# A change to a kernel

A Trainium2 kernel in Tile. Each change is traced through the code before it is run; then its result is given, and at the end why.

## The inputs

From the reference program:

~~~python
D_MODEL = 1024
BATCH = 1
SEQ = 256
DEPTH = 2
N_META = 16
D_MIX = D_MODEL
ATTN_WIDTH = D_MIX // 2
CONV_CH = D_MIX - ATTN_WIDTH
N_ATTN_HEADS = 4
V_HEAD_DIM = ATTN_WIDTH // N_ATTN_HEADS
HEAD_DIM = V_HEAD_DIM // 2
QK_WIDTH = N_ATTN_HEADS * 2 * HEAD_DIM
IN_WIDTH = 2 * QK_WIDTH + ATTN_WIDTH + 2 * CONV_CH
CONV_WIDTH = 31
D_FF = -(-8 * D_MODEL // (3 * 256)) * 256
ROPE_THETA = 10000.0
Q_BLOCK = 128
NORM_EPS = 1e-5
DEPTH_2 = 1
GDN_HEADS = 8
GDN_DK = 128
GDN_DV = 128
GDN_CONV = 4
GDN_CHUNK = 64
DIL_PATTERN = ((128, 1), (512, 4), (2048, 16))
DIL_HEADS_PER_GROUP = 4
DIL_HD = 128
DIL_BLOCK = 128
N_EXPERTS = 64
TOP_K = 8
N_GROUPS = 8
TOPK_GROUPS = 4
D_EXPERT = 256
D_SHARED = 256
ROUTE_SCALE = 2.5
MOE_TOKEN_BLOCK = 512
EPS = 1e-6
GDN_QK_W = GDN_HEADS * GDN_DK
GDN_V_W = GDN_HEADS * GDN_DV
N_DIL_GROUPS = len(DIL_PATTERN)
DIL_HEADS = N_DIL_GROUPS * DIL_HEADS_PER_GROUP
DIL_W = DIL_HEADS * DIL_HD
DIL_OUT_W = DIL_HEADS_PER_GROUP * DIL_HD
def setup_inputs(seed=0):
    out = dict(first_inputs(seed))
    for name, value in second_inputs(seed + 1).items():
        if name != "x":
            out[name + "_2"] = value
    return out
def setup_inputs(seed=0):
    import zlib
    import numpy as np
    out = dict(_drawn_inputs(seed))
    spreads = {}
    factors = {'gdn_norm_g_2': 3.454, 'dil_q_norm_g_2': 6.506, 'dil_k_norm_g_2': 4.086}
    for name, (base, spread) in spreads.items():
        noise = np.random.default_rng([zlib.crc32(name.encode()), seed]).standard_normal(out[name].shape)
        drawn = base * np.exp(spread * noise) if base else spread * noise
        out[name] = __import__('jax').numpy.asarray(drawn.astype(out[name].dtype))
    for name, factor in factors.items():
        out[name] = (out[name] * factor).astype(out[name].dtype)
    return out
~~~

## The kernel

This version passes the check below. Parts that the changes do not touch are left out, as marked.

~~~python
import math
from contextlib import ExitStack
import numpy as np
import concourse.bass as bass
import concourse.tile as tile
from concourse import mybir
from concourse._compat import with_exitstack
F32 = mybir.dt.float32
F32R = mybir.dt.float32r
I32 = mybir.dt.int32
AF = mybir.ActivationFunctionType
OP = mybir.AluOpType
NM, S, D = 16, 256, 1024
T = NM + S
QT = ((0, 16), (16, 128), (144, 128))
KC = D // 128
DFF = 2816
NF = DFF // 128
CW = 31
NEG = -1e30
PRI = 200
FIRST = 2000
LAM0 = [0.8 - 0.6 * math.exp(-0.3 * l) for l in range(2)]
EARLY = 1500
TAPS = ((0, 31),)
GQ, GK, GV, GZ, GB, DQ, DK, DV, GA, GBB = 0, 1024, 2048, 3072, 4096, 4112, 5648, 7184, 8720, 9744
BIG = 1e6
GROUPS = ((4, 64), (4, 64), (8, 32), (2, 128), (8, 32), (2, 128), (8, 32), (2, 128), (4, 64), (4, 64), (4, 64), (4, 64), (2, 128), (8, 32))
RANK = {128: 4, 64: 12, 32: 32}
CAP = np.array([64] * 4 + [128] * 8 + [64] * 20 + [32] * 32)
RING = ("xa",) * 3 + ("raw",) * 3 + ("hi",) * 3 + ("lo",) * 3 + ("xb",) * 3 + ("xc",)
SHG = 5
HG = 4
def blobs():
# ... lines 35 to 49 left out
    ang = np.tile(pos[None, :] * inv[:, None], (4, 1)).astype(f)
# ... lines 51 to 63 left out
    c3["tri8"] = np.tile((np.arange(8)[None, :] < np.arange(8)[:, None]).reshape(1, 64), (128, 1))
    c3["slot"] = np.tile(np.arange(128)[None, :] + 1 - BIG, (128, 1))
    e = np.arange(64)
    key = 63 - e + np.where(e < 4, (4 - e) * 1e5, 0)
    c3["key"] = np.tile(key[None, :], (128, 1))
# ... lines 69 to 78 left out
BLOBS = blobs()
def dap(src, off, dims):
    return bass.AP(tensor=src.tensor, offset=src.offset + off, ap=dims)
def body(tc, I, out, dbg=None, stages=("b1", "mix", "moe")):
    ctx = ExitStack()
    with ctx:
        K(ctx, tc, I, out, dbg or {}).run(stages)
class K:
    def __init__(s, ctx, tc, I, out, dbg):
        s.ctx, s.tc, s.nc, s.I, s.out, s.dbg = ctx, tc, tc.nc, I, out, dbg
# ... lines 89 to 91 left out
        s.V, s.A, s.PE, s.G, s.SP = nc.vector, nc.scalar, nc.tensor, nc.gpsimd, nc.sync
        s.cp = ctx.enter_context(tc.tile_pool(name="cp", bufs=1))
        s.wp = ctx.enter_context(tc.tile_pool(name="wp", bufs=1))
        s.hp = ctx.enter_context(tc.tile_pool(name="hp", bufs=1))
        s.bp_ = ctx.enter_context(ExitStack())
        s.bp = s.bp_.enter_context(tc.tile_pool(name="bp", bufs=1, reuse_waits="tile"))
        s.pp_ = ctx.enter_context(ExitStack())
        s.pp = s.pp_.enter_context(tc.tile_pool(name="pp", bufs=1, space=bass.MemoryType.PSUM))
    def big(s, i, dt=F32, shape=(6144,)):
        return s.bp.tile([128, *shape], dt, name="big" + "ab"[i])
    def mm(s):
        return s.pm() if s.late else s.pp.tile([128, 512], F32, name="mm", bufs=3)
    def ax(s):
        return s.pm() if s.late else s.pp.tile([128, 512], F32, name="ax", bufs=3)
    def dx(s):
        return s.pp.tile([128, 512], F32, name="dx", bufs=2)
    def consts(s, pool, i):
        arr, off = BLOBS[i]
        t = pool.tile([128, arr.shape[1]], F32, name=f"blob{i}")
        s.SP.dma_start(t, s.I[f"blob{i}"])
        return {k: t[:, o:o + n] for k, (o, n) in off.items()}
    def weights(s, src, r0, nk, c0, split=True, ld=None):
        with s.tc.high_priority(offset=PRI):
            ld = ld or src.ap[-2][0]
            raw = s.wp.tile([128, 8, 256], F32, name="raw", bufs=s.nraw)
            s.SP.dma_start(raw[:, :nk], dap(src, r0 * ld + c0, [[ld, 128], [128 * ld, nk], [1, 256]]))
            if not split:
                return raw
            hi = s.wp.tile([128, 8, 256], F32R, name="hi", bufs=s.nhi)
            lo = s.wp.tile([128, 8, 256], F32R, name="lo", bufs=s.nhi)
            h2 = (nk + 1) // 2
            for a, b in ((0, h2), (h2, nk)):
                s.A.copy(hi[:, a:b], raw[:, a:b])
                s.V.tensor_tensor(lo[:, a:b], raw[:, a:b], hi[:, a:b].bitcast(F32), op=OP.subtract)
            return hi, lo
    def mm3(s, ps, w, k, c, x, kx, t0, n, start, stop):
        a, b = w[0][:, k, c:c + 128], w[1][:, k, c:c + 128]
        xh, xl = x[0][:, kx, t0:t0 + n], x[1][:, kx, t0:t0 + n]
        s.PE.matmul(ps[:, :n], a, xh, start=start, stop=False)
        s.PE.matmul(ps[:, :n], a, xl, start=False, stop=False)
        s.PE.matmul(ps[:, :n], b, xh, start=False, stop=stop)
    def block2(s, wb, x, t0, n):
        ps = [s.mm(), s.mm()]
        tot, i = sum(nk for _, nk, _ in wb), 0
        for w, nk, k0 in wb:
            for k in range(nk):
                for p, c in zip(ps, (0, 128)):
                    s.mm3(p, w, k, c, x, k0 + k, t0, n, i == 0, i == tot - 1)
                i += 1
        return ps
    def tok2(s, w, x):
        ps = [s.mm(), s.mm()]
        for k in range(KC):
            for i, p in enumerate(ps):
                sl = slice(128 * i, 128 * i + 128)
                xh, xl = x[0][:, k, sl], x[1][:, k, sl]
                s.PE.matmul(p[:, :256], xh, w[0][:, k], start=(k == 0), stop=False)
                s.PE.matmul(p[:, :256], xh, w[1][:, k], start=False, stop=False)
                s.PE.matmul(p[:, :256], xl, w[0][:, k], start=False, stop=(k == KC - 1))
        return ps
    def rsqrt(s, out, in_, eps, scale):
        s.A.activation(out, in_, AF.Sqrt, bias=eps[:out.shape[0]], scale=scale)
        s.V.reciprocal(out, out)
    def columns(s, pool, to, names, eng, **kw):
        n = sum(r for _, r in names)
        pv = pool.tile([128, 128], F32, name="pv_" + names[0][0], **kw)
        po, o = {}, 0
        for nme, r in names:
            eng.dma_start(pv[o:o + r, :], dap(s.I[nme], 0, [[128, r], [1, 128]]))
            po[nme] = o
            o += r
        t = s.ax()
        s.PE.transpose(t[:, :n], pv[:n], s.C["ident"][:n, :n])
        pc = to.tile([128, n], F32, name="pc_" + names[0][0])
        s.V.tensor_copy(pc, t[:, :n])
        return {nme: pc[:, po[nme]:po[nme] + r] for nme, r in names}
    def run(s, stages):
        s.moe_next = "moe" in stages
        tc, cp, V = s.tc, s.cp, s.V
        with tc.high_priority(offset=FIRST):
            s.C = s.consts(cp, 0)
        s.eps5 = cp.tile([128, 1], F32, name="eps5")
        V.memset(s.eps5, 1e-5)
        s.eps6 = cp.tile([128, 1], F32, name="eps6")
        V.memset(s.eps6, 1e-6)
        if "b1" in stages:
            with tc.tile_pool(name="ap1", bufs=1) as s.ap:
                s.first_block()
        elif "mix" in stages:
            s.h = s.hp.tile([128, KC, T], F32, name="h", bufs=2)
# ... lines 182 to 184 left out
        if "mix" in stages:
            with tc.tile_pool(name="ap2", bufs=1, reuse_waits="tile") as s.ap:
                s.mixer()
        elif "moe" in stages:
            s.mod = cp.tile([128, 6, KC], F32, name="mod")
            s.SP.dma_start(s.mod, s.I["mod_in"])
            s.gf = cp.tile([128, KC], F32, name="gf")
            s.SP.dma_start(s.gf, s.I["gf_in"])
            s.xm = s.hp.tile([128, KC, T], F32, name="xm", tag="h", bufs=2)[:, :, :S]
            s.SP.dma_start(s.xm, s.I["xm_in"])
            with tc.tile_pool(name="ap2", bufs=1, reuse_waits="tile") as s.ap:
# ... lines 196 to 199 left out
        if "moe" in stages:
# ... lines 201 to 203 left out
            s.xp = s.ctx.enter_context(tc.tile_pool(name="xp", bufs=1, reuse_waits="tile"))
            s.pp = s.ctx.enter_context(tc.tile_pool(name="pq", bufs=1, space=bass.MemoryType.PSUM, reuse_waits="tile"))
            s.ap = s.ctx.enter_context(tc.tile_pool(name="ap3", bufs=1, reuse_waits="tile"))
            s.moe()
    def norm_in(s, h, g, t0, n):
        ap, A, V = s.ap, s.A, s.V
        xh = ap.tile([128, KC, T], F32R, name="xh")
        xl = ap.tile([128, KC, T], F32R, name="xl")
        ss = s.ax()
        sl = slice(t0, t0 + n)
        for k in range(KC):
# ... lines 215 to 217 left out
            sq = ap.tile([128, T], F32, name="sq", bufs=3)
            A.activation(sq[:, :n], h[:, k, sl], AF.Square)
            s.PE.matmul(ss[:, :n], s.C["ones"], sq[:, :n], start=(k == 0), stop=(k == KC - 1))
        r = ap.tile([128, T], F32, name="rstd", bufs=2)
        s.rsqrt(r[:, sl], ss[:, :n], s.eps5, 1.0 / D)
        return (xh, xl), r
    def first_params(s):
        I, V, A, PE, ap, ident = s.I, s.V, s.A, s.PE, s.ap, s.C["ident"]
        cwr = ap.tile([124, 2, 128], F32, name="cwr", tag="at", bufs=4)
        for l in range(2):
            s.G.dma_start(cwr[:, l, :], dap(I["conv_w"], l * CW * 512, [[128, 124], [1, 128]]))
        cw = ap.tile([128, 2, 124], F32, name="cw")
# ... lines 230 to 233 left out
        lamv = ap.tile([128, 4, 2, 64], F32, name="lamv", tag="vf", bufs=2)
        for i, nme in enumerate(("lam_q1", "lam_k1", "lam_q2", "lam_k2")):
            s.G.dma_start(lamv[:, i], dap(I[nme], 0, [[0, 128], [64, 2], [1, 64]]))
        lsum = ap.tile([128, 2, 2], F32, name="lsum")
        lscr = ap.tile([128, 64], F32, name="lscr")
# ... lines 239 to 243 left out
        nlam = ap.tile([128, 2], F32, name="nlam")
        V.tensor_tensor(nlam, lsum[:, 1], lsum[:, 0], op=OP.subtract)
        for l in range(2):
            V.tensor_scalar(nlam[:, l:l + 1], nlam[:, l:l + 1], -LAM0[l], None, op0=OP.add)
        return cw, nlam
    def first_block(s):
        nc, I, V, A, PE, SP, ap, cp = s.nc, s.I, s.V, s.A, s.PE, s.SP, s.ap, s.cp
        C, ident = dict(s.C), s.C["ident"]
        xin = s.big(0, F32, (2, D))
        xm = s.big(1, F32, (D,))[:NM]
        with s.tc.high_priority(offset=FIRST):
            for o in range(0, D, D // 2):
                SP.dma_start(xin[:, :, o:o + D // 2], dap(I["x"], o, [[D, 128], [128 * D, 2], [1, D // 2]]))
            SP.dma_start(xm, I["meta_tokens"])
            P = s.columns(ap, ap, (("norm1_g", 16),), SP, tag="scr", bufs=3)
        h = s.hp.tile([128, KC, T], F32, name="h", bufs=2)
        for k in range(KC):
            p = s.ax()
            ks = slice(k * 128, (k + 1) * 128)
            PE.transpose(p[:, 0:NM], xm[:, ks], ident[:NM, :NM])
            for i in range(2):
                PE.transpose(p[:, NM + i * 128:NM + (i + 1) * 128], xin[:, i, ks], ident)
            V.tensor_copy(h[:, k], p[:, :T])
        s.scr, s.row = dict(tag="scr", bufs=3), dict(tag="qraw", bufs=2)
        for l in range(2):
            w_in = I["w_in"][l]
            tq = NM if l else 0
            nq = T - tq
            x, r = s.norm_in(h, P["norm1_g"][:, 8 * l:8 * l + 8], 0, T)
            if l == 0:
                C.update(s.consts(ap, 1))
                P.update(s.columns(ap, ap, (("norm2_g", 16), ("b_glu", 16), ("conv_b", 8), ("conv_ln_g", 8), ("conv_ln_b", 8),
                                            ("subln_g", 2)), s.G, tag="scr", bufs=3))
                subg = ap.tile([128, 2], F32, name="subg")
                hbg = ap.tile([128, 2, 4], F32, name="hbg")
                hlg = ap.tile([128, 8], F32, name="hlg")
                hlb = ap.tile([128, 8], F32, name="hlb")
# ... lines 281 to 286 left out
                s.ada()
            s1 = s.big(0, F32, (NF * T,))
            s2 = s.big(1, F32, (NF * T,))
            def sub(t, o, a):
                return t[:, o:o + a * T].rearrange("p (a b) -> p a b", a=a)
            nz = 4 * (CW - 1 + T)
            z = s1[:, :nz].rearrange("p (a b) -> p a b", a=4)
            acc = sub(s1, nz, 4)
            cat = sub(s2, 0, KC)
            V.memset(z[:, :, :CW - 1], 0.0)
            for b in range(2):
# ... lines 298 to 301 left out
                for j in range(2):
                    c = 2 * b + j
                    a1 = ap.tile([128, T], F32, name="a1", bufs=2)
                    g1 = ap.tile([128, T], F32, name="g1", bufs=2)
                    V.tensor_tensor(a1, pa[j][:, :T], r, op=OP.mult)
                    V.tensor_tensor(g1, pg[j][:, :T], r, op=OP.mult)
                    A.activation(g1, g1, AF.Tanh, bias=hbg[:, l, c:c + 1], scale=0.5)
                    A.activation(a1, a1, AF.Identity, bias=P["b_glu"][:, 8 * l + c:8 * l + c + 1])
                    V.scalar_tensor_tensor(z[:, c, CW - 1:], g1, 1.0, a1, op0=OP.add, op1=OP.mult)
            crs, srs, mub = (s1[:, nz + i * T:nz + (i + 1) * T] for i in (12, 13, 14))
            V.tensor_tensor(crs, C["cos"], r, op=OP.mult)
            V.tensor_tensor(srs, C["sin"], r, op=OP.mult)
            qk = []
            for i, (t0, n) in enumerate(((tq, nq), (0, T))):
                dst = sub(s1, nz + (4 + 4 * i) * T, 4)
                qk.append(dst)
                sl = slice(t0, t0 + n)
                for b in range(2):
                    w = s.weights(w_in, 0, 8, 512 * i + 256 * b)
                    for j, p in enumerate(s.block2([(w, 8, 0)], x, t0, n)):
                        raw = ap.tile([128, T], F32, name="qraw", bufs=2)
# ... lines 323 to 331 left out
            for b in range(2):
                w = s.weights(w_in, 0, 8, 1024 + 256 * b)
                pvv = s.block2([(w, 8, 0)], x, 0, T)
                vf = ap.tile([128, 2, T], F32, name="vf", bufs=2)
# ... lines 336 to 342 left out
            for i, (q0, n) in enumerate(QT):
# ... lines 344 to 347 left out
                o_sb = ap.tile([128, 512], F32, name="osb", bufs=2)
                ss = ap.tile([128, 4], F32, name="oss", bufs=2)
                for hd in range(4):
                    st = ap.tile([128, 8], F32, name="st", bufs=8)
                    pr = ap.tile([128, 2, T], F32, name="pr", bufs=6)
# ... lines 353 to 368 left out
                    at = ap.tile([128, 3, 128], F32, name="at", bufs=4)
# ... lines 370 to 382 left out
                    scr = ap.tile([128, 128], F32, name="scr", bufs=3)
                    A.activation(scr[:n], po[:n, :128], AF.Square, accum_out=ss[:n, hd:hd + 1])
                rs = ap.tile([128, 4], F32, name="ors", bufs=2)
# ... lines 386 to 394 left out
            for c, n in s.taps:
                p = s.dx()
                for j in range(n):
                    dg = ap.tile([128, 128], F32, name="dg", bufs=4)
# ... lines 399 to 416 left out
            var = s.ax()
            A.activation(mub[:, :nq], mu[:, :nq], AF.Copy, scale=1.0 / 512)
            for c in range(4):
                V.tensor_tensor(acc[:, c, :nq], acc[:, c, :nq], mub[:, :nq], op=OP.subtract)
                sq = ap.tile([128, T], F32, name="sq", bufs=3)
                A.activation(sq[:, :nq], acc[:, c, :nq], AF.Square)
                PE.matmul(var[:, :nq], C["ones"], sq[:, :nq], start=(c == 0), stop=(c == 3))
            sd = ap.tile([128, T], F32, name="sd")
            s.rsqrt(sd[:, :nq], var[:, :nq], s.eps5, 1.0 / 512)
            for c in range(4):
                i = 4 * l + c
                V.tensor_tensor(acc[:, c, :nq], acc[:, c, :nq], sd[:, :nq], op=OP.mult)
                th = ap.tile([128, T], F32, name="sq", bufs=3)
                A.activation(th[:, :nq], acc[:, c, :nq], AF.Tanh, bias=hlb[:, i:i + 1], scale=hlg[:, i:i + 1])
                A.activation(acc[:, c, :nq], acc[:, c, :nq], AF.Identity, bias=P["conv_ln_b"][:, i:i + 1],
                             scale=P["conv_ln_g"][:, i:i + 1])
                V.scalar_tensor_tensor(acc[:, c, :nq], th[:, :nq], 1.0, acc[:, c, :nq], op0=OP.add, op1=OP.mult)
                V.tensor_scalar(cat[:, 4 + c, tq:], acc[:, c, :nq], 0.5, None, op0=OP.mult)
            h1 = s.hp.tile([128, KC, T], F32, name="h", bufs=2)
            for b in range(2):
# ... lines 437 to 444 left out
                for j in range(4):
                    V.tensor_tensor(h1[:, 4 * b + j, tq:], ps[j][:, :nq], h[:, 4 * b + j, tq:], op=OP.add)
            x, r = s.norm_in(h1, P["norm2_g"][:, 8 * l:8 * l + 8], tq, nq)
            fh = s.big(0, F32R, (NF, T))
            fl = s.big(1, F32R, (NF, T))
            for b in range(NF // 2):
# ... lines 451 to 454 left out
                for j in range(2):
                    f = 2 * b + j
                    g1 = ap.tile([128, T], F32, name="g1", bufs=2)
                    u1 = ap.tile([128, T], F32, name="a1", bufs=2)
# ... lines 459 to 462 left out
                    A.copy(fh[:, f, tq:], u1[:, :nq])
                    V.tensor_tensor(fl[:, f, tq:], u1[:, :nq], fh[:, f, tq:].bitcast(F32), op=OP.subtract)
            h = s.hp.tile([128, KC, T], F32, name="h", bufs=2)
            for b in range(4):
                ws = [(s.weights(I["w_down"][l], k0 * 128, nk, 256 * b), nk, k0) for k0, nk in ((0, 8), (8, 8), (16, 6))]
                for j, p in enumerate(s.block2(ws, (fh, fl), tq, nq)):
                    V.tensor_tensor(h[:, 2 * b + j, tq:], p[:, :nq], h1[:, 2 * b + j, tq:], op=OP.add)
        s.h = h
    def ada(s):
        I, V, A, ap = s.I, s.V, s.A, s.ap
        s.P2 = s.columns(ap, s.cp, (("b_ada_2", 48), ("c_2", 8), ("g_mix_2", 8), ("g_ffn_2", 8), ("final_g", 8),
                              ("gdn_norm_g_2", 1), ("dil_q_norm_g_2", 1), ("dil_k_norm_g_2", 1)), s.G, **s.scr)
        s.cs = s.cp.tile([128, KC], F32, name="cs")
        A.activation(s.cs, s.P2["c_2"], AF.Silu)
        s.sel = s.cp.tile([128, 1], F32, name="sel")
        V.memset(s.sel, 1.0 / 32)
        s.mod = s.cp.tile([128, 6, KC], F32, name="mod")
        s.nada = 0
    def ada_parts(s, n):
        V, A, PE, ap = s.V, s.A, s.PE, s.ap
        mod = s.mod.rearrange("p a b -> p (a b)")
        for i in range(s.nada, s.nada + n):
            w = s.weights(s.I["w_ada_2"][0], 0, 8, 256 * i, False)
            p = s.dx()
            for k in range(KC):
                q = 32 * (k % 4)
                PE.matmul(p[q:q + 32, :256], s.cs[:, k:k + 1].to_broadcast([128, 32]), w[:, k],
                          start=(k < 4), stop=(k >= 4))
            row = ap.tile([128, 256], F32, name="adarow", **s.row)
            A.copy(row, p[:, :256])
            for j in range(2):
                PE.matmul(p[:, 256 + j:257 + j], row[:, 128 * j:128 * j + 128], s.sel, start=True, stop=True)
            V.tensor_tensor(mod[:, 2 * i:2 * i + 2], p[:, 256:258], s.P2["b_ada_2"][:, 2 * i:2 * i + 2], op=OP.add)
        s.nada += n
    def mixer(s):
        nc, I, V, A, PE, SP, ap, cp = s.nc, s.I, s.V, s.A, s.PE, s.SP, s.ap, s.cp
        s.C2 = s.consts(ap, 2)
        C, C2, ident = s.C, s.C2, s.C["ident"]
        if not hasattr(s, "mod"):
            s.scr = s.row = dict(tag="sc", bufs=6)
            s.ada()
            s.ada_parts(24)
        P, mod, h = s.P2, s.mod, s.h
        w_in = I["w_in_2"][0]
        hs = slice(NM, T)
        gm = cp.tile([128, KC], F32, name="gm")
        V.scalar_tensor_tensor(gm, mod[:, 1], 1.0, P["g_mix_2"], op0=OP.add, op1=OP.mult)
        V.tensor_tensor(gm, gm, P["final_g"], op=OP.mult)
        gf = cp.tile([128, KC], F32, name="gf")
        V.scalar_tensor_tensor(gf, mod[:, 4], 1.0, P["g_ffn_2"], op0=OP.add, op1=OP.mult)
        s1, s2 = s.ax(), s.ax()
        for k in range(KC):
            a = ap.tile([128, S], F32, name="nsq", tag="sc", bufs=6)
            A.activation(a, h[:, k, hs], AF.Square)
            PE.matmul(s1[:, :S], C["ones"], a, start=(k == 0), stop=(k == KC - 1))
            b = ap.tile([128, S], F32, name="nsq", tag="sc", bufs=6)
            A.activation(b, h[:, k, hs], AF.Square, scale=P["final_g"][:, k:k + 1])
            PE.matmul(s2[:, :S], C["ones"], b, start=(k == 0), stop=(k == KC - 1))
        r1 = ap.tile([128, S], F32, name="r1", tag="Xp")
        s.rsqrt(r1, s1[:, :S], s.eps5, 1.0 / D)
        r2 = ap.tile([128, S], F32, name="r2", tag="Yp")
        V.tensor_tensor(r2, s2[:, :S], r1, op=OP.mult)
        V.tensor_tensor(r2, r2, r1, op=OP.mult)
        s.rsqrt(r2, r2, s.eps6, 1.0 / D)
        V.tensor_tensor(r2, r2, r1, op=OP.mult)
        xh = ap.tile([128, KC, S], F32R, name="hh")
        xl = ap.tile([128, KC, S], F32R, name="hl")
        x = (xh, xl)
        for k in range(KC):
            t = ap.tile([128, S], F32, name="nt", tag="sc", bufs=6)
            V.tensor_tensor(t, h[:, k, hs], r2, op=OP.mult)
            A.activation(xh[:, k], t, AF.Identity, bias=mod[:, 0, k:k + 1], scale=gm[:, k:k + 1])
            V.tensor_scalar(t, t, gm[:, k:k + 1], mod[:, 0, k:k + 1], op0=OP.mult, op1=OP.add)
            V.tensor_tensor(xl[:, k], t, xh[:, k].bitcast(F32), op=OP.subtract)
        x2 = s.hp.tile([128, KC, T], F32, name="x2", tag="h", bufs=2)[:, :, :S]
        for k in range(KC):
            V.scalar_tensor_tensor(x2[:, k], h[:, k, hs], P["final_g"][:, k:k + 1], r1, op0=OP.mult, op1=OP.mult)
        if "x2" in s.dbg:
            SP.dma_start(s.dbg["x2"], x2)
        ypre = s.hp.tile([128, KC, T], F32, name="ypre", tag="h", bufs=2)[:, :, :S]
        s.b0, s.b1 = s.big(0), s.big(1)
        s.gdn_scalars(x, w_in)
        ybf = ap.tile([128, 4, S], F32, name="ybf")
# ... lines 546 to 552 left out
        yb = (ap.tile([128, 4, S], F32R, name="ybh", tag="vb"), ap.tile([128, 4, S], F32R, name="ybl", tag="o_t"))
        A.copy(yb[0], ybf)
        V.tensor_tensor(yb[1], ybf, yb[0].bitcast(F32), op=OP.subtract)
        late = s.big(1, F32R, (3, 8, S))
        ya = (late[:, 0], late[:, 1])
        for b in range(4):
            w = s.weights(w_in, 0, 8, GZ + 256 * b)
            for j, p in enumerate(s.block2([(w, 8, 0)], x, 0, S)):
                hd = 2 * b + j
                z = ap.tile([128, S], F32, name="zs", tag="sc", bufs=6)
                A.activation(z, p[:, :S], AF.Silu)
                V.tensor_tensor(ypre[:, hd], ypre[:, hd], z, op=OP.mult)
                A.copy(ya[0][:, hd], ypre[:, hd])
                V.tensor_tensor(ya[1][:, hd], ypre[:, hd], ya[0][:, hd].bitcast(F32), op=OP.subtract)
        mh = late[:, 2]
        ml = ap.tile([128, KC, S], F32R, name="ml", tag="kvf")
        for b in range(4):
            sg = []
            for c0 in (GA, GBB):
                w = s.weights(w_in, 0, 8, c0 + 256 * b)
                for p in s.block2([(w, 8, 0)], x, 0, S):
                    g = ap.tile([128, S], F32, name="gate", tag="sc", bufs=6)
# ... lines 575 to 590 left out
        xm = s.hp.tile([128, KC, T], F32, name="xm", tag="h", bufs=2)[:, :, :S]
# ... lines 592 to 603 left out
    def gdn_scalars(s, x, w_in):
        I, V, A, PE, ap = s.I, s.V, s.A, s.PE, s.ap
        raw = ap.tile([128, KC, 16], F32, name="wba", tag="sc", bufs=6)
        hi = ap.tile([128, KC, 16], F32R, name="wbah", tag="sc", bufs=6)
        lo = ap.tile([128, KC, 16], F32R, name="wbal", tag="sc", bufs=6)
# ... lines 609 to 611 left out
        V.tensor_tensor(lo, raw, hi.bitcast(F32), op=OP.subtract)
# ... lines 613 to 616 left out
        ba = ap.tile([16, S], F32, name="ba_f", tag="sc", bufs=6)
# ... lines 618 to 622 left out
        par = ap.tile([128, 2, 8], F32, name="gpar")
        for i, n in enumerate(("gdn_a_log_2", "gdn_dt_bias_2")):
            s.G.dma_start(par[:, i], dap(I[n], 0, [[0, 128], [1, 8]]))
        def tl(n):
            return ap.tile([128, 2, 8], F32, name=n)
        beta, g, e, u = tl("beta"), tl("g"), tl("g_e"), tl("g_u")
        A.activation(beta, t3[:, :, 0:8], AF.Exp, scale=-1.0)
        V.tensor_scalar(beta, beta, 1.0, None, op0=OP.add)
# ... lines 631 to 634 left out
        V.tensor_scalar(g, g, 0.0, None, op0=OP.max)
        V.tensor_scalar(u, e, 1.0, None, op0=OP.add)
        V.scalar_tensor_tensor(e, u, -1.0, e, op0=OP.add, op1=OP.subtract)
        V.tensor_tensor(g, g, e, op=OP.subtract)
        A.activation(u, u, AF.Ln)
        V.tensor_tensor(g, g, u, op=OP.add)
# ... lines 641 to 652 left out
        cwr = ap.tile([96, 128], F32, name="gcwr", tag="sc", bufs=6)
# ... lines 654 to 656 left out
        s.gcw = ap.tile([128, 96], F32, name="gcw")
        V.tensor_copy(s.gcw, t[:, :96])
    def gdn(s, x, w_in, grp, ypre):
        nc, I, V, A, PE, ap = s.nc, s.I, s.V, s.A, s.PE, s.ap
        C, C2, ident = s.C, s.C2, s.C["ident"]
        h0 = grp * HG
        NU = 2 * HG
        hsl = slice(h0, h0 + HG)
        gs = s.gs
        def per(t, c):
            return t[:, c, hsl, None].to_broadcast([128, HG, 128])
        qkb = s.b1[:, :2048].rearrange("p (a b c d) -> p a b c d", a=HG, b=2, c=2)
        kvf = ap.tile([128, 2, HG, S], F32, name="kvf")
        kf, vf = kvf[:, 0], kvf[:, 1]
        rq = ap.tile([128, 2, HG], F32, name="rq", bufs=2)
        rk = ap.tile([128, 2, HG], F32, name="rk", bufs=2)
        pq = s.ax()
        for kind, c0 in enumerate((GK, GV, GQ)):
            for b in range(HG // 2):
                w = s.weights(w_in, 0, 8, c0 + 128 * h0 + 256 * b)
                for j, p in enumerate(s.block2([(w, 8, 0)], x, 0, S)):
                    hd = 2 * b + j
                    ct = (c0 // 128) + h0 + hd
                    acc = ap.tile([128, S], F32, name="cacc", tag="sc", bufs=6)
# ... lines 681 to 685 left out
                    if kind == 2:
                        A.activation(qkb[:, hd, :, 0, :], acc.rearrange("p (a b) -> p a b", a=2), AF.Silu)
                        sq = ap.tile([128, S], F32, name="nsq", tag="sc", bufs=6)
# ... lines 689 to 696 left out
        vb = ap.tile([128, 2, HG, 128], F32, name="vb")
        for c in range(2):
# ... lines 699 to 702 left out
            for hd in range(HG):
                scr = ap.tile([128, 128], F32, name="scr", bufs=3)
# ... lines 705 to 721 left out
        AQ = s.b1[:, 4096:].rearrange("p (a b c) -> p a b c", a=NU, b=2)
        for c in range(2):
            dt = ap.tile([128, HG, 128], F32, name="DT", tag="wT")
# ... lines 725 to 738 left out
        X = ap.tile([128, NU, 32], F32, name="Xp")
        Yp = ap.tile([128, NU, 32], F32, name="Yp")
        eye = C2["eye32"]
        def v3(p, n=32):
            return p[:, :NU * n].rearrange("p (a b) -> p a b", b=n)
        for lev in (1, 2, 4, 8, 16):
# ... lines 745 to 750 left out
            U = ap.tile([128, NU, 32], F32, name="Ulev", bufs=2)
# ... lines 752 to 762 left out
        inv = ap.tile([128, NU, 192], F32, name="inv", tag="kvf")
        G = s.G
# ... lines 765 to 770 left out
        U = ap.tile([128, NU, 32], F32, name="Ulev", bufs=2)
# ... lines 772 to 793 left out
        U2 = ap.tile([128, NU, 64], F32, name="U64", tag="u1")
# ... lines 795 to 800 left out
        def b3(p):
            return p.rearrange("p (a b) -> p a b", b=128)
        u1 = ap.tile([128, HG, 128], F32, name="u1")
# ... lines 804 to 807 left out
        st = ap.tile([128, HG, 128], F32, name="Sst")
# ... lines 809 to 812 left out
        o = ap.tile([128, 2, HG, 128], F32, name="o_t")
# ... lines 814 to 817 left out
        wT = ap.tile([128, HG, 128], F32, name="wT", tag="wT")
# ... lines 819 to 821 left out
        A.activation(wT, b3(p), AF.Copy, scale=-1.0)
# ... lines 823 to 826 left out
        vn = ap.tile([128, HG, 128], F32, name="vn", tag="u1")
# ... lines 828 to 838 left out
        so = ap.tile([128, 2, HG], F32, name="so", bufs=2)
        for c in range(2):
            for hd in range(HG):
                scr = ap.tile([128, 128], F32, name="scr", bufs=3)
                A.activation(scr, o[:, c, hd], AF.Square, scale=rq[:, c, hd:hd + 1], accum_out=so[:, c, hd:hd + 1])
        s.rsqrt(so, so, s.eps6, 1.0 / 128)
        V.tensor_tensor(so, so, rq, op=OP.mult)
# ... lines 846 to 851 left out
    def dilated(s, x, w_in, pair, yb):
        nc, I, V, A, PE, ap = s.nc, s.I, s.V, s.A, s.PE, s.ap
        C2, ident = s.C2, s.C["ident"]
        gg = ap.tile([128, 1], F32, name="dgg")
        V.tensor_scalar(gg, s.P2["dil_q_norm_g_2"], s.P2["dil_k_norm_g_2"], 128 ** -0.5, op0=OP.mult, op1=OP.mult)
        qf, kf, vt = (s.b0[:, 1536 * i:1536 * i + 1536].rearrange("p (a b c) -> p a b c", a=3, b=2) for i in range(3))
        for kind, (c0, dst) in enumerate(((DK, kf), (DQ, qf), (DV, None))):
            for g in range(3):
                w = s.weights(w_in, 0, 8, c0 + 512 * g + 256 * pair)
                for i, p in enumerate(s.tok2(w, x)):
# ... lines 862 to 864 left out
                    ss = ap.tile([128, 2], F32, name="dss", bufs=3)
                    tk = ap.tile([128, 2, 128], F32, name="dtk", bufs=2)
                    p3 = p[:, :256].rearrange("p (a b) -> p a b", a=2)
                    for j in range(2):
                        scr = ap.tile([128, 128], F32, name="dscr")
# ... lines 870 to 877 left out
        yt = ap.tile([128, 2, 2, 128], F32, name="dyt")
        for j in range(2):
            for i in range(2):
                nk = 128 * (i + 1)
                pr = s.b0[:, 4608 + 768 * i:5376 + 768 * i]
                st = ap.tile([128, 4], F32, name="dst", bufs=3)
# ... lines 884 to 901 left out
                pT = ap.tile([128, 768], F32, name="dpT", tag="dpT", bufs=1)
# ... lines 903 to 920 left out
    def score_begin(s):
        ap, PE = s.ap, s.PE
        s.C3 = s.consts(s.cp, 3)
        s.wr = [ap.tile([128, 4, 64], F32, name="wr", tag="sc", bufs=6) for _ in range(2)]
        for i, w in enumerate(s.wr):
            s.SP.dma_start(w, dap(s.I["w_router_2"], 512 * 64 * i, [[64, 128], [128 * 64, 4], [1, 64]]))
        s.rb = s.cp.tile([128, 64], F32, name="rb")
# ... lines 928 to 932 left out
        s.br = s.cp.tile([128, 64], F32, name="br")
        s.A.copy(s.br, p[:, :64])
        s.lg, s.sst, s.ss = (s.dx(), s.dx()), (s.ax(), s.ax()), s.ax()
    def score_tile(s, xm, k):
        ap, A, PE = s.ap, s.A, s.PE
        sq = ap.tile([128, S], F32, name="msq", tag="sc", bufs=6)
        A.activation(sq, xm[:, k], AF.Square)
        PE.matmul(s.ss[:, :S], s.C["ones"], sq, start=(k == 0), stop=(k == KC - 1))
        for i, p in enumerate(s.sst):
            PE.matmul(p[:, 0:1], sq[:, 128 * i:128 * i + 128], s.C["ones"][:, 0:1], start=(k == 0), stop=(k == KC - 1))
        xg = ap.tile([128, S], F32, name="xg", tag="sc", bufs=6)
        A.activation(xg, xm[:, k], AF.Copy, scale=s.gf[:, k:k + 1])
        for i, p in enumerate(s.lg):
            PE.matmul(p[:, :64], xg[:, 128 * i:128 * i + 128], s.wr[k // 4][:, k % 4], start=(k == 0),
                      stop=(k == KC - 1))
    def scores(s):
        V, A, PE = s.V, s.A, s.PE
        rt = s.cp.tile([128, 2], F32, name="rt")
        for i in range(2):
            A.activation(rt[:, i:i + 1], s.sst[i][:, 0:1], AF.Sqrt, bias=s.eps6, scale=1.0 / D)
        V.reciprocal(rt, rt)
        s.sc = s.cp.tile([128, 2, 64], F32, name="scores")
        for i in range(2):
            V.scalar_tensor_tensor(s.sc[:, i], s.lg[i][:, :64], rt[:, i:i + 1], s.br, op0=OP.mult, op1=OP.add)
        A.activation(s.sc, s.sc, AF.Exp, scale=-1.0)
    def score_end(s):
        ap, V, A, PE, mod = s.ap, s.V, s.A, s.PE, s.mod
        with s.tc.high_priority(offset=PRI):
            s.scores()
        r = ap.tile([128, S], F32, name="mr", tag="sc", bufs=6)
        s.rsqrt(r, s.ss[:, :S], s.eps6, 1.0 / D)
        s.h2 = s.hp.tile([128, KC, T], F32, name="h2", tag="h", bufs=2)[:, :, :S]
        for k in range(KC):
            t = ap.tile([128, S], F32, name="msq", tag="sc", bufs=6)
            V.tensor_tensor(t, s.xm[:, k], r, op=OP.mult)
            A.activation(s.h2[:, k], t, AF.Identity, bias=mod[:, 3, k:k + 1], scale=s.gf[:, k:k + 1])
    def pm(s):
        return s.pp.tile([128, 512], F32, name="pm", bufs=4)
    def accbank(s, i):
        return s.pp.tile([128, 512], F32, name=f"acc{i}")
    def early(s):
        s.nearly = getattr(s, "nearly", -1) + 1
        return s.accbank(s.nearly % 4)
    def moe(s):
        nc, I, V, A, PE, SP, ap, cp, tc = s.nc, s.I, s.V, s.A, s.PE, s.SP, s.ap, s.cp, s.tc
        C, C3, ident = s.C, s.C3, s.C["ident"]
        mod, xm = s.mod, s.xm
        h2, sc, rb = s.h2, s.sc, s.rb
        hth = ap.tile([128, 2, 8, 128], F32R, name="hth")
        htl = ap.tile([128, 2, 8, 128], F32R, name="htl")
# ... lines 983 to 993 left out
        with tc.high_priority(offset=EARLY):
            ws = s.load([0, 1]) + s.load([2, 3])
        with tc.high_priority(offset=PRI):
# ... lines 997 to 1001 left out
        at = dict(RANK)
# ... lines 1003 to 1016 left out
        for j in range(2):
            for i in range(2):
                js = slice(512 * j, 512 * j + 512)
                t = ap.tile([128, 512], F32, name="fin", tag="yh", bufs=2)
# ... lines 1021 to 1025 left out
    def residual(s):
        A, PE, ap, ident = s.A, s.PE, s.ap, s.C["ident"]
        xt = s.hp.tile([128, KC, T], F32, name="xt", tag="h", bufs=2)
        xt = xt.rearrange("p a b -> p (a b)")[:, :2 * D].rearrange("p (a b) -> p a b", a=2)
        gt2 = ap.tile([128, D], F32, name="gt2")
# ... lines 1031 to 1042 left out
    def route(s, sc, rb):
        V, PE, ap, C, C3 = s.V, s.PE, s.ap, s.C, s.C3
        V.tensor_scalar(sc, sc, 1.0, None, op0=OP.add)
        V.reciprocal(sc, sc)
        sel = ap.tile([128, 2, 8, 8], F32, name="sel")
        sel2 = sel.rearrange("p a b c -> p a (b c)")
        V.tensor_tensor(sel2, sc, rb[:, None, :].to_broadcast([128, 2, 64]), op=OP.add)
        srt = ap.tile([128, 2, 8, 8], F32, name="srt")
# ... lines 1051 to 1053 left out
        gsc = ap.tile([128, 2, 8], F32, name="gsc")
        V.tensor_tensor(gsc, srt[:, :, :, 0], srt[:, :, :, 1], op=OP.add)
        gt = ap.tile([128, 2, 8, 8], F32, name="gt")
        a = gsc[:, :, None, :].to_broadcast([128, 2, 8, 8])
        b = gsc[:, :, :, None].to_broadcast([128, 2, 8, 8])
        V.tensor_tensor(gt, a, b, op=OP.is_equal)
        V.tensor_tensor(gt.rearrange("p a b c -> p a (b c)"), gt.rearrange("p a b c -> p a (b c)"),
                        C3["tri8"][:, None, :].to_broadcast([128, 2, 64]), op=OP.mult)
        V.tensor_tensor(srt, a, b, op=OP.is_gt)
        V.tensor_tensor(gt, gt, srt, op=OP.add)
        V.tensor_reduce(gsc, gt, axis=mybir.AxisListType.X, op=OP.add)
        V.tensor_scalar(gsc, gsc, 3.5, None, op0=OP.is_lt)
        V.tensor_scalar(gsc, gsc, -1.0, -NEG, op0=OP.add, op1=OP.mult)
        V.tensor_tensor(sel, sel, gsc[:, :, :, None].to_broadcast([128, 2, 8, 8]), op=OP.add)
        m8 = ap.tile([128, 2, 8], F32, name="m8")
        rep = ap.tile([128, 2, 64], F32, name="rep")
# ... lines 1070 to 1072 left out
        M = ap.tile([128, 2, 64], F32, name="M")
        V.tensor_tensor(M, rep, sel2, op=OP.not_equal)
        cw = ap.tile([128, 2, 64], F32, name="cwt")
        V.tensor_tensor(cw, sc, M, op=OP.mult)
        sm = ap.tile([128, 2], F32, name="sm")
        V.tensor_reduce(sm, cw, axis=mybir.AxisListType.X, op=OP.add)
        V.reciprocal(sm, sm)
        V.tensor_scalar(sm, sm, 2.5, None, op0=OP.mult)
# ... lines 1081 to 1084 left out
    def places(s, M, n):
        V, PE, C = s.V, s.PE, s.C
        pos = s.ap.tile([128, 2, n], F32, name=f"pos{n}")
        for i in range(2):
            p = s.early()
            PE.matmul(p[:, :n], C["triu"], M[:, i, :n], start=True, stop=(i == 0))
            if i:
                PE.matmul(p[:, :n], C["ones"], M[:, 0, :n], start=False, stop=True)
            V.scalar_tensor_tensor(pos[:, i], M[:, i, :n], -BIG, p[:, :n], op0=OP.mult, op1=OP.add)
        return pos
    def order(s):
        V, A, PE, ap, C, C3, M = s.V, s.A, s.PE, s.ap, s.C, s.C3, s.M
# ... lines 1097 to 1101 left out
        s.st = st = ap.tile([64, 8], F32, name="ost")
        V.tensor_copy(st[:, 0:1], p[:64, 0:1])
        V.scalar_tensor_tensor(st[:, 1:2], p[:64, 0:1], 64.0, C3["keyc"][:64], op0=OP.mult, op1=OP.add)
        kr = ap.tile([64, 64], F32, name="okr")
        V.scalar_tensor_tensor(kr, q[:64, :64], 64.0, C3["key"][:64], op0=OP.mult, op1=OP.add)
        V.scalar_tensor_tensor(kr, kr, st[:, 1:2], C["ones"][:64, :64], op0=OP.is_gt, op1=OP.mult,
                               accum_out=st[:, 2:3])
        V.tensor_scalar(st[:, 2:3], st[:, 2:3], 1 - BIG, None, op0=OP.add)
        P = ap.tile([64, 64], F32, name="oP")
        V.tensor_scalar(P, C3["slot"][:64, :64], st[:, 2:3], None, op0=OP.is_equal)
        t = s.early()
        PE.matmul(t[:1, 0:64], C3["row"][:64], P, start=True, stop=True)
        s.ids = ap.tile([1, 64], I32, name="ids")
        V.tensor_copy(s.ids, t[:1, 0:64])
        Ms, s.cws = (ap.tile([128, 2, 64], F32, name=n) for n in ("Ms", "cws"))
        for src, dst in ((M, Ms), (s.cw, s.cws)):
# ... lines 1118 to 1120 left out
            sT = ap.tile([64, 256], F32, name="osT", tag="sil", bufs=2)
# ... lines 1122 to 1127 left out
        s.P = P
    def wtile(s, tag):
        pool, n = {"xa": (s.xp, 3), "xb": (s.xp, 3), "xc": (s.ap, 1)}.get(tag, (s.wp, 3))
        return pool.tile([128, 2048], F32, name="we", tag=tag, bufs=n)
    def load(s, es, ring=RING):
        I, SP = s.I, s.SP
# ... lines 1134 to 1149 left out
    def shared(s, h2, wsg, wsu, wsd):
        V, A, PE, ap = s.V, s.A, s.PE, s.ap
        sg = ap.tile([128, 2, S], F32, name="shg")
# ... lines 1153 to 1168 left out
    def group(s, pos, cw, ws, c, first=False, last=False):
        V, A, PE, ap = s.V, s.A, s.PE, s.ap
        ident = s.C["ident"]
        n, ne = 256 // c, 128 // c
        oh = ap.tile([128, 2, n, c], F32R, name="oh", tag="oh", bufs=2)
# ... lines 1174 to 1176 left out
        xT = ap.tile([128, 8, 256], F32, name="xT")
# ... lines 1178 to 1185 left out
        for ps in range(2):
# ... lines 1187 to 1195 left out
            ohT = ap.tile([128, 256], F32R, name="ohT", bufs=2)
            A.copy(ohT, p[:, :256])
            cs = ap.tile([128, 1], F32, name="cs", bufs=2)
# ... lines 1199 to 1207 left out
            sil = ap.tile([128, 256], F32, name="sil", bufs=2)
            A.activation(sil, gu[:, :256], AF.Silu)
            hp = ap.tile([128, 2, 128], F32, name="hp", bufs=2)
# ... lines 1211 to 1215 left out
            hT = ap.tile([128, 2, 128], F32, name="hT", bufs=2)
            A.copy(hT, p[:, :256].rearrange("p (a b) -> p a b", a=2))
            beg, fin = first and ps == 0, last and ps == 1
            for j in range(2):
# ... lines 1220 to 1224 left out
                yh = ap.tile([128, 512], F32R, name="yh", bufs=2)
                yl = ap.tile([128, 512], F32R, name="yl", bufs=2)
# ... lines 1227 to 1232 left out
    def further(s):
        V, A, PE, ap, C3, C, st = s.V, s.A, s.PE, s.ap, s.C3, s.C, s.st
# ... lines 1235 to 1245 left out
        s.left = ap.tile([1, 1], I32, name="left")
# ... lines 1247 to 1249 left out
        it = ap.tile([64, 2, 64], F32, name="fit")
# ... lines 1251 to 1259 left out
        s.fe = ap.tile([128, 3, 64], F32, name="fe")
        V.tensor_copy(s.fe, p[:, :192].rearrange("p (a b) -> p a b", a=3))
        V.tensor_scalar(s.fe[:, 1], s.fe[:, 1], 1 - BIG, None, op0=OP.add)
    def pick(s, r, move, po, co):
        V, ap = s.V, s.ap
        eq = ap.tile([128, 64], F32, name="peq", bufs=2)
        V.tensor_scalar(eq, s.C3["slot"][:, :64], r, None, op0=OP.is_equal)
        scr = ap.tile([128, 64], F32, name="pscr", bufs=2)
        for i in range(2):
            V.scalar_tensor_tensor(scr, eq, 1.0, s.pos[:, i], op0=OP.mult, op1=OP.mult, accum_out=po[:, i])
            V.scalar_tensor_tensor(scr, eq, 1.0, s.cws[:, i], op0=OP.mult, op1=OP.mult, accum_out=co[:, i])
        V.tensor_scalar(po, po, move, None, op0=OP.subtract)
    def overflow(s, res, gt2):
        nc, V, A, PE, ap, tc, SP, I = s.nc, s.V, s.A, s.PE, s.ap, s.tc, s.SP, s.I
        ident = s.C["ident"]
        cnt = ap.tile([128, 1], F32, name="vcnt")
        V.memset(cnt, 1 - BIG)
        n = nc.values_load(s.left[0:1, 0:1], min_val=0, max_val=64)
        with tc.For_i(0, n, 1):
            oneh = ap.tile([128, 64], F32, name="voneh")
            V.tensor_scalar(oneh, s.C3["slot"][:, :64], cnt, None, op0=OP.is_equal)
            V.tensor_scalar(cnt, cnt, 1.0, None, op0=OP.add)
            ev = ap.tile([128, 3], F32, name="vev")
            scr = ap.tile([128, 64], F32, name="vscr")
            for i in range(3):
                V.scalar_tensor_tensor(scr, oneh, 1.0, s.fe[:, i], op0=OP.mult, op1=OP.mult, accum_out=ev[:, i:i + 1])
            ei = ap.tile([1, 1], I32, name="vei")
            V.tensor_copy(ei, ev[:1, 0:1])
            rv = SP.value_load(ei[0:1, 0:1], min_val=0, max_val=63)
            po = ap.tile([128, 2, 1], F32, name="vpo")
            co = ap.tile([128, 2, 1], F32, name="vco")
            s.pick(ev[:, 1:2], ev[:, 2:3], po, co)
            w = s.load([rv], ("raw",))[0]
            oh = ap.tile([128, 2, 64], F32, name="voh", tag="oh", bufs=2)
            V.tensor_tensor(oh, po.to_broadcast([128, 2, 64]), s.C3["slot"][:, None, :64].to_broadcast([128, 2, 64]),
                            op=OP.is_equal)
# ... lines 1296 to 1301 left out
            xT = ap.tile([128, 8, 64], F32, name="vxT", tag="xT")
# ... lines 1303 to 1308 left out
            ohT = ap.tile([64, 256], F32, name="vohT", tag="ohT", bufs=2)
            A.copy(ohT, p[:64, :256])
            cs = ap.tile([64, 1], F32, name="vcs")
# ... lines 1312 to 1316 left out
            sil = ap.tile([64, 256], F32, name="vsil", tag="sil", bufs=2)
            A.activation(sil, gu[:64, :256], AF.Silu)
            hp = ap.tile([64, 2, 128], F32, name="vhp", tag="hp", bufs=2)
# ... lines 1320 to 1324 left out
            hT = ap.tile([128, 2, 64], F32, name="vhT", tag="hT", bufs=2)
            A.copy(hT, p[:, :128].rearrange("p (a b) -> p a b", a=2))
            for j in range(2):
# ... lines 1328 to 1331 left out
                y = ap.tile([64, 512], F32, name="vy", tag="yl", bufs=2)
                A.copy(y, py[:64])
                for i in range(2):
                    p = s.pm()
                    PE.matmul(p, ohT[:, 128 * i:128 * i + 128], y, start=True, stop=True)
                    t = ap.tile([128, 512], F32, name="fin", tag="yh", bufs=2)
                    V.tensor_tensor(t, p, gt2[:, js], op=OP.mult)
                    V.tensor_tensor(res[:, i, js], t, res[:, i, js], op=OP.add)
_INS = ["x", "meta_tokens", "norm1_g", "w_in", "b_glu", "conv_w", "conv_b", "conv_ln_g", "conv_ln_b", "lam_q1", "lam_k1",
# ... lines 1341 to 1344 left out
def kernel(**inputs):
# ... lines 1346 to 1350 left out
    aps = {n: nc.dram_tensor(f"in_{n}", a.shape, mybir.dt.from_np(a.dtype), kind="ExternalInput").ap()
           for n, a in arrays.items()}
    out = nc.dram_tensor("out_0", (1, S, D), F32, kind="ExternalOutput").ap()
# ... lines 1354 to 1358 left out
~~~

## The check

Each version is built for the chip and then run in the instruction-level simulator with its race detector on. The run must end, and the outputs must be finite and agree with the reference within bounds. A version can fail by a data race, a semaphore race, a deadlock, NaN or inf, wrong values, a read of memory that it has not written, or a refusal by the build. The simulator fills memory that was never written with NaN and refuses most reads of bytes that still belong to an earlier tile. Tile gives a tile its slot at its first write; tiles of one tag take their slots in the order in which the code first writes them, while other ready work may be reordered; a deadlock over slots is found when the kernel is built.

## Change 1, to the kernel above

~~~diff
--- before.py
+++ after.py
@@ -265,6 +265,7 @@
                 PE.transpose(p[:, NM + i * 128:NM + (i + 1) * 128], xin[:, i, ks], ident)
             V.tensor_copy(h[:, k], p[:, :T])
         s.scr, s.row = dict(tag="scr", bufs=3), dict(tag="qraw", bufs=2)
+        s.nsq = dict(tag="sq", bufs=3)
         for l in range(2):
             w_in = I["w_in"][l]
             tq = NM if l else 0
@@ -463,11 +464,15 @@
                     A.copy(fh[:, f, tq:], u1[:, :nq])
                     V.tensor_tensor(fl[:, f, tq:], u1[:, :nq], fh[:, f, tq:].bitcast(F32), op=OP.subtract)
             h = s.hp.tile([128, KC, T], F32, name="h", bufs=2)
+            if l:
+                s.mix_begin()
             for b in range(4):
                 ws = [(s.weights(I["w_down"][l], k0 * 128, nk, 256 * b), nk, k0) for k0, nk in ((0, 8), (8, 8), (16, 6))]
                 for j, p in enumerate(s.block2(ws, (fh, fl), tq, nq)):
                     V.tensor_tensor(h[:, 2 * b + j, tq:], p[:, :nq], h1[:, 2 * b + j, tq:], op=OP.add)
-        s.h = h
+                    if l:
+                        s.mix_tile(h, h1, 2 * b + j)
+        s.h, s.hg = h, h1
     def ada(s):
         I, V, A, ap = s.I, s.V, s.A, s.ap
         s.P2 = s.columns(ap, s.cp, (("b_ada_2", 48), ("c_2", 8), ("g_mix_2", 8), ("g_ffn_2", 8), ("final_g", 8),
@@ -494,47 +499,57 @@
                 PE.matmul(p[:, 256 + j:257 + j], row[:, 128 * j:128 * j + 128], s.sel, start=True, stop=True)
             V.tensor_tensor(mod[:, 2 * i:2 * i + 2], p[:, 256:258], s.P2["b_ada_2"][:, 2 * i:2 * i + 2], op=OP.add)
         s.nada += n
+    def mix_begin(s):
+        P, V, cp = s.P2, s.V, s.cp
+        s.gm = cp.tile([128, KC], F32, name="gm")
+        V.scalar_tensor_tensor(s.gm, s.mod[:, 1], 1.0, P["g_mix_2"], op0=OP.add, op1=OP.mult)
+        V.tensor_tensor(s.gm, s.gm, P["final_g"], op=OP.mult)
+        s.msum = (s.ax(), s.ax())
+    def mix_tile(s, h, hg, k):
+        A, PE, hs = s.A, s.PE, slice(NM, T)
+        for p, g in zip(s.msum, (1.0, s.P2["final_g"][:, k:k + 1])):
+            a = s.ap.tile([128, S], F32, name="nsq", **s.nsq)
+            A.activation(a, h[:, k, hs], AF.Square, scale=g)
+            PE.matmul(p[:, :S], s.C["ones"], a, start=(k == 0), stop=(k == KC - 1))
+        A.activation(hg[:, k, hs], h[:, k, hs], AF.Copy, scale=s.gm[:, k:k + 1])
     def mixer(s):
         nc, I, V, A, PE, SP, ap, cp = s.nc, s.I, s.V, s.A, s.PE, s.SP, s.ap, s.cp
         s.C2 = s.consts(ap, 2)
         C, C2, ident = s.C, s.C2, s.C["ident"]
         if not hasattr(s, "mod"):
-            s.scr = s.row = dict(tag="sc", bufs=6)
+            s.scr = s.row = s.nsq = dict(tag="sc", bufs=6)
             s.ada()
             s.ada_parts(24)
+            s.mix_begin()
+            s.hg = s.hp.tile([128, KC, T], F32, name="hg", tag="h", bufs=2)
+            for k in range(KC):
+                s.mix_tile(s.h, s.hg, k)
         P, mod, h = s.P2, s.mod, s.h
         w_in = I["w_in_2"][0]
         hs = slice(NM, T)
-        gm = cp.tile([128, KC], F32, name="gm")
-        V.scalar_tensor_tensor(gm, mod[:, 1], 1.0, P["g_mix_2"], op0=OP.add, op1=OP.mult)
-        V.tensor_tensor(gm, gm, P["final_g"], op=OP.mult)
         gf = cp.tile([128, KC], F32, name="gf")
         V.scalar_tensor_tensor(gf, mod[:, 4], 1.0, P["g_ffn_2"], op0=OP.add, op1=OP.mult)
-        s1, s2 = s.ax(), s.ax()
-        for k in range(KC):
-            a = ap.tile([128, S], F32, name="nsq", tag="sc", bufs=6)
-            A.activation(a, h[:, k, hs], AF.Square)
-            PE.matmul(s1[:, :S], C["ones"], a, start=(k == 0), stop=(k == KC - 1))
-            b = ap.tile([128, S], F32, name="nsq", tag="sc", bufs=6)
-            A.activation(b, h[:, k, hs], AF.Square, scale=P["final_g"][:, k:k + 1])
-            PE.matmul(s2[:, :S], C["ones"], b, start=(k == 0), stop=(k == KC - 1))
-        r1 = ap.tile([128, S], F32, name="r1", tag="Xp")
-        s.rsqrt(r1, s1[:, :S], s.eps5, 1.0 / D)
-        r2 = ap.tile([128, S], F32, name="r2", tag="Yp")
-        V.tensor_tensor(r2, s2[:, :S], r1, op=OP.mult)
-        V.tensor_tensor(r2, r2, r1, op=OP.mult)
-        s.rsqrt(r2, r2, s.eps6, 1.0 / D)
-        V.tensor_tensor(r2, r2, r1, op=OP.mult)
+        s1, s2 = s.msum
+        with s.tc.high_priority(offset=PRI):
+            m1 = ap.tile([128, S], F32, name="m1", tag="Yp")
+            A.activation(m1, s1[:, :S], AF.Identity, bias=s.eps5, scale=1.0 / D)
+            r2 = ap.tile([128, S], F32, name="r2", tag="Xp")
+            V.tensor_scalar(r2, m1, 1e-6, None, op0=OP.mult)
+            V.scalar_tensor_tensor(r2, s2[:, :S], 1.0 / D, r2, op0=OP.mult, op1=OP.add)
+            A.activation(r2, r2, AF.Sqrt)
+            V.reciprocal(r2, r2)
         xh = ap.tile([128, KC, S], F32R, name="hh")
         xl = ap.tile([128, KC, S], F32R, name="hl")
         x = (xh, xl)
         for k in range(KC):
             t = ap.tile([128, S], F32, name="nt", tag="sc", bufs=6)
-            V.tensor_tensor(t, h[:, k, hs], r2, op=OP.mult)
-            A.activation(xh[:, k], t, AF.Identity, bias=mod[:, 0, k:k + 1], scale=gm[:, k:k + 1])
-            V.tensor_scalar(t, t, gm[:, k:k + 1], mod[:, 0, k:k + 1], op0=OP.mult, op1=OP.add)
-            V.tensor_tensor(xl[:, k], t, xh[:, k].bitcast(F32), op=OP.subtract)
-        x2 = s.hp.tile([128, KC, T], F32, name="x2", tag="h", bufs=2)[:, :, :S]
+            V.tensor_tensor(t, s.hg[:, k, hs], r2, op=OP.mult)
+            A.activation(xh[:, k], t, AF.Identity, bias=mod[:, 0, k:k + 1])
+            V.scalar_tensor_tensor(xl[:, k], t, mod[:, 0, k:k + 1], xh[:, k].bitcast(F32), op0=OP.add, op1=OP.subtract)
+        r1 = m1
+        A.activation(r1, m1, AF.Sqrt)
+        V.reciprocal(r1, r1)
+        x2 = h[:, :, hs]
         for k in range(KC):
             V.scalar_tensor_tensor(x2[:, k], h[:, k, hs], P["final_g"][:, k:k + 1], r1, op0=OP.mult, op1=OP.mult)
         if "x2" in s.dbg:
~~~

### Trace

1. Hunks in order.
 - `s.nsq = dict(tag="sq", bufs=3)`: keyword arguments for a scratch tile in the `ap1` pool.
 - The down-projection loop of layer 1 gains `mix_begin()` before the loop and `mix_tile(h, h1, 2*b+j)` after each of its eight adds; `s.hg` becomes `h1`.
 - `mix_begin` makes `gm` in `cp` and takes two `ax` PSUM tiles as `s.msum`. `mix_tile` makes two squares, two matmuls, and a scaled copy into `hg[:, k, 16:272]`.
 - The mixer drops its own sum loop and the `gm` block. `m1` takes tag `Yp` and `r2` takes tag `Xp`. `hh`/`hl` are built from `hg`, `r1` reuses `m1`, and `x2` becomes a view of `h`.

2. Is `s.mod[:, 1]` written before `mix_begin` reads it? `ada_parts` part i writes columns 2i and 2i+1, so row 1 (columns 8 to 15) needs parts 4 to 7. The calls inside `first_block` are on left-out lines. However, the mixer calls `ada_parts(24)` only when `mod` is absent, and its early `gf` line needs row 4, that is parts 16 to 19. The printed down loop and the tail of `first_block` contain no call. Parts up to 19 are therefore issued in the layer loop before layer 1's down loop, which covers parts 4 to 7. `s.P2` lives in `cp` through `columns(ap, s.cp, ...)`, so it also outlives `ap1`.

3. PSUM supply. `ax` has `bufs=3`, and each `[128, 512]` F32 tile is 2 KiB, one bank. In layer 1 the last earlier `ax` users are `var`, ended by `s.rsqrt(sd...)`, and the `norm_in` sum, ended by its rsqrt. `msum` then holds two slots until the mixer. The down loop draws only on `mm`: `block2` takes two of its three, and each is freed by the add into `h`. The next `ax` users are in `gdn_scalars` and `gdn`, written after `s1` and `s2` are read, and a third slot is free besides. No cycle of slots forms.

4. Accumulation in `msum`. Trip k=0 uses `start=True` on both banks, k=1 to 6 use neither flag, and k=7 uses `stop=True`. The Trainium skill's PSUM page says a first matmul clears the written bits of its whole bank on the quadrants it writes; here each group owns its bank, so neither group's start touches the other. `block2`'s interleaved groups sit in `mm` banks. The matmuls carry data dependences on `a`, which waits for the square, which waits for the add.

5. Scratch `nsq`: `[128, 256]` F32 under tag `sq`, whose other tiles are `[128, 272]`, so the slot size is unchanged. Sixteen tiles rotate through three slots. Each is released by its matmul, which waits on nothing later. In the mixer-only path, `s.nsq` is set in the same statement as `s.scr`, before `mix_tile` uses it.

6. Does overwriting `h1` destroy something still needed? For k=0 the add reads `h1[:, 0, 16:]`, then `hg[:, 0, 16:272]` is written. For k=3 (b=1, j=1) only row 3 is touched, and k=7 touches only row 7. Later adds read only their own row. `norm_in(h1, ...)` finished reading before `fh`/`fl` could be produced, and Tile orders the write after those reads. With `tq=16` for layer 1, both tiles hold columns 16 to 271, exactly `hs`; columns below 16 of these versions are never read.

7. Slots of tag `h`, two in all. Initial h takes A, h1 of layer 0 takes B, its output A, h1 of layer 1 B, and the final h takes A after the layer-1 residual adds release the input. B now stays live as `hg` until the `nt` loop, and A stays as `x2`. `ypre` needs B, whose last reader is `V.tensor_tensor(t, s.hg[:, k, hs], r2, ...)`, depending on nothing from `ypre`. `xm` follows ypre while `x2` stays live, as before: formerly x2 and ypre were the two live tiles, and now h and ypre are. `h2` comes after `x2` is consumed. The demand never exceeds two. The reads of `x2` and the writes of `xm` are on left-out lines, but the view keeps shape `[128, 8, 256]` with row stride 272.

8. In-place `x2[:, k] = h[:, k, hs] * final_g * r1`: input and output are the same elements at the same step, with no shifted overlap. The other readers of `h`, the squares and the `Copy` into `hg`, precede it in code and are tracked as write-after-read. No later printed line needs raw `h`.

9. Arithmetic. Formerly r1 = 1/sqrt(s1/D + 1e-5) and r2 = r1/sqrt(s2·r1²/D + 1e-6). Dividing through by r1 gives 1/sqrt(s2/D + 1e-6/r1²), and 1/r1² is m1. The new lines compute `m1*1e-6` and then `s2/D + r2`, followed by the root and reciprocal, so they are equal. `gm` contains (1+mod1)·g_mix·final_g. `hg*r2` plus `mod[:, 0]` therefore gives the old affine value. `xl` is `(t + bias) - xh`, the residue of the same sum, so the split stays tight. The values are finite: `m1` is at least 1e-5.

10. Is `m1` spoiled before `r2` uses it? `V.tensor_scalar(r2, m1, 1e-6, ...)` precedes `A.activation(r1, m1, AF.Sqrt)` in code, and the priority block cannot reverse a tracked dependence. `Xp` and `Yp` have `[128, 8, 32]` later users, 1024 bytes per partition, equal to `[128, 256]` F32. The later `Xp` waits on the `nt` loop and the later `Yp` on the x2 loop. Neither loop needs `gdn` output.

11. Operand rules. `V.scalar_tensor_tensor(r2, s2, 1/D, r2)` has one PSUM input and one SBUF input; the PSUM page's limit of one PSUM tensor for VectorE is kept. ScalarE reads PSUM `s1` while VectorE reads `s2`: different banks, with all matmuls into them complete by dependence. `AF.Copy` with a column `scale` already occurs in `score_tile`, and Silu without bias in `ada`. All new SBUF outputs are full 128-partition tiles.

12. Pool change from `ap1` to `ap2`. `msum` is in `pp`, `gm` in `cp`, and `h`/`hg` in `hp`, none of which closes between the two in the printed lines. `m1`'s raised priority may advance it, but its inputs come from the last `nsq` matmuls, which never wait on `ap2`. Removed local `gm` has no printed later use; left-out mixer lines cannot be checked for it.

13. Weighing: no fault appears on the printed lines. The riskiest access is the overwrite of `h1` as `hg`, closed by the add that reads only row `2 * b + j` before `mix_tile` writes that row. Next is the two-slot `h` tag, closed by the `nt` loop releasing `hg` before `ypre`. The version is expected to pass.

Verdict before the run: it passes the check (chance of passing: 88 in 100).

### Result

The version passed the check.

## Why change 1 passed

A near version deadlocked:

~~~text
DeadlockException: Deadlock detected!
Tile r1_7720 (needed by I-7721, InstActivation from kernel.py::550) is waiting for a slot of tag 'Yp' of pool 'ap2' (bufs=1); all of that tag's slots are held by m1_7679.
Tile kvf_9643 (needed by I-9710, InstActivation from kernel.py::709) is waiting for a slot of tag 'kvf' (without tag= or offset=, a tile's tag is its name) of pool 'ap2' (bufs=1); all of that tag's slots are held by inv_8676.
Tile cacc_9915 (needed by I-9916, InstActivation from kernel.py::696) is waiting for a slot of tag 'sc' of pool 'ap2' (bufs=6); all of that tag's slots are held by cacc_9705, cacc_9711, cacc_9775, cacc_9781, cacc_9845, cacc_9851.
[cut]
~~~

From that version to this one:

~~~diff
--- before.py
+++ after.py
@@ -547,5 +547,5 @@
             A.activation(xh[:, k], t, AF.Identity, bias=mod[:, 0, k:k + 1])
             V.scalar_tensor_tensor(xl[:, k], t, mod[:, 0, k:k + 1], xh[:, k].bitcast(F32), op0=OP.add, op1=OP.subtract)
-        r1 = ap.tile([128, S], F32, name="r1", tag="Yp")
+        r1 = m1
         A.activation(r1, m1, AF.Sqrt)
         V.reciprocal(r1, r1)
~~~

The weakest place is tag `Yp` of pool `ap2`, which has one slot. `m1` takes it, and `r1` is computed from `m1` after the `nt` loop. In this version `r1 = m1`, so `A.activation(r1, m1, AF.Sqrt)` and `V.reciprocal(r1, r1)` work in place inside the tile that already owns the slot, and no second slot is asked for.

The near version instead wrote `r1 = ap.tile([128, S], F32, name="r1", tag="Yp")`. The activation that makes the first write to that tile also reads `m1`. `m1` cannot be released before that activation has read it, and the activation cannot start before `m1` is released. The message names exactly this: "Tile r1_7720 (needed by I-7721, InstActivation" waits for `Yp`, "all of that tag's slots are held by m1_7679". The `kvf` and `cacc` lines are further waits in a message that is cut; that they follow from the first is likely, not shown.

The rule, that a tile gets its slot at its first write and holds it through its last reader, comes from the check's description and the message. `m1` in turn is freed after the `x2` loop, which needs nothing from the later `Yp` tile.

The trace in hindsight. Step 10 decided it: it orders the read of `m1` for `r2` before the in-place root, and frees `Yp` by the x2 loop. It did not ask what a separate `r1` under `Yp` would have done. Step 7's "B now stays live as `hg` until the `nt` loop" holds against the code; so does the slot alternation. Step 10's 1024 bytes recounts: 8·32·4 = 256·4. Step 5's sixteen tiles is 8·2.

Step 2 inferred the unseen `ada_parts` calls, steps 7 and 12 left unseen mixer lines open, and step 3 rested partly on left-out `ax` users. The pass settles these in the simulator; a chip was not run.

To carry over. When a value derived from a tile is put under the same single-slot tag as its source, check whether the first write of the new tile also reads the source; if it does, the slot can never change hands, whereas writing in place needs no new slot.
